# A change to a kernel

A Trainium2 kernel in Tile. Each change is traced through the code before it is run; then its result is given, and at the end why.

## The inputs

From the reference program:

~~~python
D_MODEL = 2048
BATCH = 1
SEQ = 128
DEPTH = 1
DEC_BATCH = 1
DEC_SEQ = 256
PAST_LEN = 128
GRID_W = 64
HEAD_DIM = 128
W_A = D_MODEL // 4
W_B = D_MODEL // 4
W_C = D_MODEL // 4
W_D = D_MODEL // 4
N_HEADS_A = W_A // HEAD_DIM
N_HEADS_B = W_B // HEAD_DIM
N_GROUPS_D = 4
GROUP_D = W_D // N_GROUPS_D
POOL_WINDOWS = (2, 4, 8, 16)
CHUNK_A = 64
CHUNK_B = 128
CONV_W = 3
D_FF = 5632
EPS = 1e-6
SPLIT_SIZES = (W_A,) * 5 + (W_B,) * 2 + (W_C,) * 3 + (W_D,)
D_IN = sum(SPLIT_SIZES)
SPLIT_POINTS = [int(v) for v in np.cumsum(SPLIT_SIZES)[:-1]]
kernel_name = 'hymba_style_diffusion_hgrn2_sgu_conv_pool_step'
_first_inputs = setup_inputs
_narrow_inputs = setup_inputs
~~~

The reference program's inputs, by name, type and shape:

~~~text
x_prompt: float32 [1, 128, 2048]
x_sample: float32 [1, 256, 2048]
c: float32 [1, 2048]
state_hgrn: float32 [1, 1, 2, 4, 128, 128]
c_ctx: float32 [2048]
w_ada: float32 [1, 2048, 12288]
b_ada: float32 [1, 12288]
norm_mix: float32 [1, 2048]
norm_ffn: float32 [1, 2048]
w_in: float32 [1, 2048, 5632]
lb_logits: float32 [1, 2, 512]
hgrn_norm: float32 [1, 512]
sgu_norm: float32 [1, 512]
w_sgu: float32 [1, 4, 128, 128]
b_sgu: float32 [1, 4, 128]
w_conv_c: float32 [1, 3, 512]
w_pool: float32 [1, 4, 128, 128]
pool_scale: float32 [1, 512]
w_out: float32 [1, 2048, 2048]
w_up: float32 [1, 2048, 11264]
w_conv_ffn: float32 [1, 3, 11264]
w_down: float32 [1, 5632, 2048]
norm_final: float32 [2048]
~~~

## The kernel

This version passes the check below. Parts that the changes do not touch are left out, as marked.

~~~python
import numpy as np
import concourse.bass as bass
import concourse.tile as tile
from concourse import mybir
from concourse._compat import with_exitstack
F32 = mybir.dt.float32
F32R = mybir.dt.float32r
U8 = mybir.dt.uint8
AF = mybir.ActivationFunctionType
ALU = mybir.AluOpType
PSUM = bass.MemoryType.PSUM
P = 128
D = 2048
KD = D // P
T = 384
TP = 128
TS = 256
NG = 3
D_FF = 5632
GRID_W = 64
EPS = 1e-6
RANGES = ((0, TP, 0), (TP, T, 1))
WINDOWS = (2, 4, 8, 16)
LEVELS = (1, 2, 4, 8, 16, 32, 64)
PAD = 8
PW = PAD + TP + 2 * PAD + TS + PAD
OFF = (PAD, PAD + TP + 2 * PAD)
W_V, W_GBV, W_U, W_DX, W_CC, W_CH, W_CB, W_H0 = range(8)
N_WIN = 11
DUOS = ((W_V, W_GBV), (W_U, W_DX))
ROUNDS = ((0, 2), (2, 6), (6, 16))
ADA_PE = ((3, (0, 1)), (4, (0,)))
ADA_LAST = (4, (1,))
ADA_DVE = ((2, (0, 1, 2, 3)), (5, (0, 1, 2, 3)))
START = ((), ((1,), (2,)), ((3, 4), (5, 6), (7,)))
WARM = (6, 8)
START_DVE = (3,)
PE_PER_DVE = 1.0
RATE2 = 1.1
PARTS = ((0, 16), (16, 14), (30, 14))
SMALLS = (
    ("c", 32), ("norm_mix", 16), ("norm_ffn", 16), ("norm_final", 16), ("b_ada", 96),
    ("hgrn_norm", 4), ("sgu_norm", 4), ("pool_scale", 4), ("lb", 8),
    ("wcc", 12), ("wcf", 264),
)
T_DMA = 1.46
TABLES = (AF.Silu, AF.Sigmoid, AF.Gelu_apprx_tanh, AF.Exp, AF.Sqrt)
T_MM = 0.165
T_MM512 = 0.218
class Engine:
    def __init__(self, eng, pipe, key, fixed, slow, fast, quick):
        self._e, self._p, self._k = eng, pipe, key
        self._f, self._s, self._q, self._quick = fixed, slow, fast, quick
    table = None
    def __getattr__(self, name):
        f = getattr(self._e, name)
        if name == "dma_start":
            return f
        rate = self._q if name in self._quick else self._s
        def call(*args, **kw):
            out = kw["out"] if "out" in kw else args[0]
            n = 1
            for d in out.shape[1:]:
                n *= d
            cost = self._f + rate * n
            if name == "activation":
                cost += 0.09 * any(not isinstance(kw.get(x, 0.0), float) for x in ("scale", "bias"))
                func = kw.get("func", args[2])
                if func in TABLES and func != self.table:
                    self.table, cost = func, cost + 1.28
            self._p.book(self._k, cost)
            return f(*args, **kw)
        return call
class Pipe:
    def __init__(self, nc, pools, look_dma, look_split, backlog):
        self.nc = nc
        self.V = Engine(nc.vector, self, "d", 0.075, 1.04e-3, 0.52e-3, ("tensor_copy", "tensor_scalar"))
        self.S = Engine(nc.scalar, self, "a", 0.1, 0.83e-3, 0.83e-3, ())
        self.pools = pools
        self.LD, self.LS = look_dma, look_split
        self.backlog = backlog
        self.chunks = []
        self.threads = []
        self.now = 0.0
        self.clock = {"d": 0.0, "a": 0.0, "q": 12.0}
        self.end = 0.0
    def add(self, **chunk):
        self.chunks.append(chunk)
    def book(self, key, cost):
        self.clock[key] = max(self.clock[key], self.now) + cost
        self.end = max(self.end, self.clock[key])
    def dma(self, c):
        raw = self.pools["raw" if c.get("spare") is None else "spare"].tile([P, 1024], F32, tag="raw", name="raw")
        self.nc.sync.dma_start(raw, c["src"])
        c["raw"] = raw
        self.clock["q"] = max(self.clock["q"], self.now) + T_DMA
        c["there"] = self.clock["q"] + 2.0
    def split(self, c):
        if not c.get("split", True):
            return 0
        def gen():
            c["hi"] = self.pools["hi"].tile([P, 1024], F32R, tag="hi", name="whi")
            c["lo"] = self.pools["lo"].tile([P, 1024], F32R, tag="lo", name="wlo")
            self.S.copy(c["hi"], c["raw"])
            yield
            self.V.tensor_sub(c["lo"], c["raw"], c["hi"].bitcast(F32))
# ... lines 107 to 111 left out
    hold = True
    def spawn(self, gen, delay=0.0):
        self.threads.append([gen, self.clock[delay] + 0.1 if isinstance(delay, str) else self.now + delay])
    def start(self, gen):
        self.spawn(gen)
        self.step(self.threads[-1])
    def step(self, th):
        self.end = self.now
        try:
            wait = next(th[0])
        except StopIteration:
            self.threads.remove(th)
            if th[0] in self.splits:
                self.splits.remove(th[0])
            return False
        th[1] = self.clock[wait] + 0.1 if isinstance(wait, str) else max(self.end, self.now) + (wait or 0.1)
        return True
    def run_threads(self):
        for th in list(self.threads):
            own = th[0] in self.splits
            if own and self.hold:
                continue
            while th in self.threads and th[1] <= self.now and (own or max(self.clock["d"], self.clock["a"]) - self.now < self.backlog):
                self.step(th)
    def finish(self, gen=None):
        while True:
            left = [th for th in self.threads if gen is None or th[0] is gen]
            if not left:
                return
            for th in left:
                while self.step(th):
                    pass
    def run(self):
# ... lines 145 to 148 left out
        for i in range(-1, n):
            while loaded < n:
                if "early" in self.chunks[loaded]:
                    loaded += 1
                    continue
                first = self.chunks[loaded].get("spare")
                if first is not None and i < first:
                    break
                if first is None and sum(c.get("spare") is None for c in self.chunks[i + 1:loaded]) >= self.LD:
                    break
                self.dma(self.chunks[loaded])
                loaded += 1
            while nxt < loaded and ahead < self.LS + (i >= 0):
                ahead += self.split(self.chunks[nxt])
                nxt += 1
            if i < 0:
                continue
            c = self.chunks[i]
            ahead -= c.get("split", True)
            if c.get("pre"):
                c["pre"]()
            if self.now < c["there"]:
                self.now = c["there"]
                self.run_threads()
            if c.get("gen"):
                self.finish(c["gen"])
            for cost in c["mm"](c):
                self.now += cost
                self.run_threads()
            self.chunks[i] = c = {"spare": c.get("spare")}
@with_exitstack
def trunk(ctx, tc, a, o):
    nc = tc.nc
    const = ctx.enter_context(tc.tile_pool(name="const", bufs=1))
    wp = ctx.enter_context(tc.tile_pool(name="wp", bufs=1))
    sp = ctx.enter_context(tc.tile_pool(name="sp", bufs=20))
    hp = ctx.enter_context(tc.tile_pool(name="hp", bufs=1))
    tmp = ctx.enter_context(tc.tile_pool(name="tmp", bufs=2))
    psa = ctx.enter_context(tc.tile_pool(name="psa", bufs=4, space=PSUM))
    psm = ctx.enter_context(tc.tile_pool(name="psm", bufs=4, space=PSUM))
    class WPool:
        def __init__(self, bufs):
            self.bufs = bufs
        def tile(self, *args, **kw):
            return wp.tile(*args, bufs=self.bufs, **kw)
    class Spare:
        def tile(self, shape, dtype, tag, name):
            return sp.tile(shape, dtype, tag="s", name=name)
    pipe = Pipe(nc, {"spare": Spare(), "raw": WPool(5), "hi": WPool(3), "lo": WPool(3)}, 5, 2, 2.5)
    V, S, G, PE, SY = pipe.V, pipe.S, nc.gpsimd, nc.tensor, nc.sync
    def slot(name, dtype=F32, shape=(P, 4, T)):
        return sp.tile(list(shape), dtype, tag="s", name=name)
    def row_tile(name):
        return tmp.tile([P, T], F32, name=name, tag="t", bufs=3)
    def wide(name):
        return hp.tile([P, 512], F32, name=name, tag="v2", bufs=4)
    def pair(name):
        return hp.tile([P, 2, T], F32, name=name, tag="kq", bufs=6)
    def acc(name):
        return psa.tile([P, 512], F32, tag="acc", name=name)
    def misc(name):
        return psm.tile([P, 512], F32, tag="m", name=name)
    def pe(cost, out, *args, **kw):
        PE.matmul(out, *args, **kw)
        pipe.now += cost
    n_small = sum(n for _, n in SMALLS)
    x = [slot(f"x{i}") for i in range(4)]
    sm = const.tile([P, n_small], F32, name="sm")
    posr = const.tile([P, 32], F32, name="posr")
    pos = wide("pos")
    misc_c = const.tile([P, 2 * P], F32, name="misc_c")
    def load_x(i, t, q):
        q.dma_start(t, a["xT"][i * 512:(i + 1) * 512].rearrange("(k p) t -> p k t", p=P))
# ... lines 222 to 232 left out
    at, off = {}, 0
    for name, n in SMALLS:
        at[name] = sm[:, off:off + n]
# ... lines 236 to 240 left out
    eps = const.tile([P, 1], F32, name="eps")
    G.memset(eps, EPS)
    warm = const.tile([P, 1], F32, name="warm")
    mhalf = const.tile([P, 4], F32, name="mhalf")
    G.memset(mhalf, -0.5)
    masks = const.tile([P, 8, P], U8, name="masks")
    mix = {}
    sqacc = const.tile([P, T], F32, name="sqacc")
    mods = const.tile([P, 6, KD, 2], F32, name="mods")
    def late_constants():
        lower_bounds()
        for i in range(2):
            m = wide("mload")
            G.dma_start(m, a["masks"][:, 512 * i:512 * (i + 1)])
            V.tensor_copy(masks[:, 4 * i:4 * i + 4].rearrange("p l t -> p (l t)"), m)
    def mixer_weights():
        t = slot("mixw", shape=(P, 12, P))
        mix["wsT"], mix["wpl"], mix["bsg"] = t[:, 0:4], t[:, 4:8], t[:, 8:12]
        G.dma_start(mix["wsT"], a["w_sguT"].rearrange("h s p -> s h p"))
        G.dma_start(mix["wpl"], a["w_pool"].rearrange("g i o -> i g o"))
        G.dma_start(mix["bsg"], a["b_sgu"].rearrange("(o n) -> o n", o=1).to_broadcast([P, 512]).rearrange("q (h p) -> q h p", h=4))
    def mixer_state():
        mix["st0"] = slot("st0", shape=(P, 8, P))
        G.dma_start(mix["st0"], a["state"].rearrange("d h k v -> k (d h) v"))
    lb8 = at["lb"]
    lbt = const.tile([P, 4, 8], F32, name="lbt")
    lb, omlb = lbt[:, 0], lbt[:, 1]
    def lower_bounds():
        V.tensor_max(lbt[:, 0], lb8, lb8)
        V.tensor_sub(lbt[:, 1], lb8, lbt[:, 0])
        S.activation(lbt[:, 2], lbt[:, 1], AF.Exp)
        V.reciprocal(lbt[:, 3], lbt[:, 2])
        V.tensor_mul(lbt[:, 2], lbt[:, 2], lbt[:, 3])
        V.tensor_sub(lb, lbt[:, 2], lbt[:, 2])
        V.tensor_scalar(out=omlb, in0=lb, scalar1=-1.0, scalar2=1.0, op0=ALU.mult, op1=ALU.add)
    pick = const.tile([P, 64], F32, name="pick")
    G.memset(pick, 0.0)
    G.memset(pick[:, 31:32], 1.0)
    svp = const.tile([P, 64], F32, name="svp")
# ... lines 280 to 283 left out
    def mean_square_rows(ps, sq):
        for g in range(NG):
            pe(0.21, ps[:, g:g + 1], sq[:, g * P:(g + 1) * P], one1, start=True, stop=True)
    def rstd_of(ps, n, count, name):
        r = tmp.tile([P, n], F32, name=f"{name}_r")
        V.tensor_scalar(out=r, in0=ps[:, 0:n], scalar1=1.0 / count, scalar2=EPS, op0=ALU.mult, op1=ALU.add)
        q = tmp.tile([P, n], F32, name=f"{name}_q")
        G.tensor_tensor(out=q, in0=r, in1=mhalf[:, 0:n], op=ALU.pow)
        return q
    def diags(q):
        out = []
        for g in range(NG):
            dg = tmp.tile([P, P], F32, name="dg", bufs=3)
            V.tensor_scalar(out=dg, in0=ident, scalar1=q[:, g:g + 1], scalar2=None, op0=ALU.mult)
            out.append(dg)
        return out
    def broadcast_rows(dst, dgs):
        for g in range(NG):
            pe(0.22, dst[:, g * P:(g + 1) * P], ones, dgs[g], start=True, stop=True)
    bc1 = tmp.tile([P, T], F32, name="bc1", bufs=1)
    def add_pos(xt, i, pos, posr):
        lat = xt[:, :, TP:T].rearrange("p k (r c) -> p k r c", c=GRID_W)
        if i < 2:
            add = posr[:, 16 * i:16 * i + 16].rearrange("p (k c) -> p k c", c=4).unsqueeze(3).to_broadcast([P, 4, 4, GRID_W])
        else:
            add = pos[:, 256 * (i - 2):256 * (i - 1)].rearrange("p (k c) -> p k c", c=GRID_W).unsqueeze(2).to_broadcast([P, 4, 4, GRID_W])
        for k in range(4):
            V.tensor_add(lat[:, k], lat[:, k], add[:, k])
    n1 = {}
    def input_squares(i):
        add_pos(x[i], i, pos, posr)
        n1[i] = slot("sq0")
        for k in range(0, 4, 2):
            S.activation(n1[i][:, k:k + 2], x[i][:, k:k + 2], AF.Square)
    def keep_warm(n):
        ps = misc("ps_warm")
        for _ in range(n):
            PE.matmul(ps[:, 0:2 * P], ident, misc_c, start=True, stop=True)
    def input_pairs(i):
        V.tensor_add(n1[i][:, 0:2], n1[i][:, 0:2], n1[i][:, 2:4])
    def input_sums(i):
        if i == 0:
            n1["ps"] = misc("ps_n1")
        for k in range(2):
            PE.matmul(n1["ps"][:, 0:T], ones, n1[i][:, k], start=i == 0 and k == 0, stop=i == 3 and k == 1)
    def input_norm():
        v1 = row_tile("v1")
        S.activation(v1, n1["ps"][:, 0:T], AF.Sqrt, bias=eps, scale=1.0 / D)
        V.reciprocal(bc1, v1)
    def columns(ps, n, place):
        tr = tmp.tile([P, 8, 32], F32, name="tr")
        V.transpose(tr[:, 0:n].rearrange("p j c -> p (j c)"), ps[:, 0:32 * n])
        j0 = 0
        for i, k0, m in place:
            dst = mods[:, i, k0:k0 + m]
            V.tensor_add(dst, tr[:, j0:j0 + m, 0:2], b_ada[:, i, k0:k0 + m].unsqueeze(2).to_broadcast([P, m, 2]))
            if i in (1, 4):
                nm = at["norm_mix" if i == 1 else "norm_ffn"][:, k0:k0 + m]
                V.scalar_tensor_tensor(out=dst, in0=dst, scalar=1.0, in1=nm.unsqueeze(2).to_broadcast([P, m, 2]), op0=ALU.add, op1=ALU.mult)
            j0 += m
    ada_ps = {}
    def ada_pe(src, key, k0, nk, place, then=None):
        w = 256 // nk
        def mm(c):
            if k0 == 0:
                ada_ps[key] = misc("ps_ada")
            ps = ada_ps[key]
            raw = c["raw"].rearrange("p (k s n) -> p k s n", k=nk, s=4)
            for k in range(k0, k0 + nk):
                for s in range(4):
                    PE.matmul(ps[32 * s:32 * s + 32, 0:w], svp[:, 2 * k:2 * k + 32], raw[:, k - k0, s], start=k == 0, stop=k == KD - 1, tile_position=(0, 32 * s))
                yield 0.07 + w * 0.00167
            if k0 + nk == KD:
                def later():
                    columns(ada_ps.pop(key), w // 32, place)
                    yield
                    if then:
                        then()
                pipe.spawn(later(), 0.2)
        return dict(src=src, mm=mm, split=False)
    def ada_mod_pe(i, halves=(0, 1)):
        return [ada_pe(a["w_ada_pe"][i - 2, h, k], (i, h), k, 1, [(i, 8 * h, 8)]) for h in halves for k in range(KD)]
    ada_acc, pending, ada_done = {}, [], {}
    def ada_dve(src, key, k2, place, then=None):
        def mm(c):
            raw = c["raw"].rearrange("p (k n) -> p k n", k=2)
            if k2 == 0:
                while len(pending) > 1:
                    pipe.finish(pending.pop(0))
                ada_acc[key] = [wide("aacc0"), wide("aacc1")]
            t = ada_acc[key]
            for kk in range(2):
                k = 2 * k2 + kk
                for v in range(2):
                    if k == 0:
                        V.tensor_scalar(out=t[v], in0=raw[:, kk], scalar1=sv[:, k, v:v + 1], scalar2=None, op0=ALU.mult)
                    else:
                        V.scalar_tensor_tensor(out=t[v], in0=raw[:, kk], scalar=sv[:, k, v:v + 1], in1=t[v], op0=ALU.mult, op1=ALU.add)
            if k2 == 7:
                def later():
                    ps = misc("ps_mod")
                    for v in range(2):
                        for s in range(4):
                            PE.matmul(ps[32 * s:32 * s + 32, 0:P], pick[:, 31 - v:63 - v], t[v][:, s * P:(s + 1) * P], start=v == 0, stop=v == 1, tile_position=(0, 32 * s))
                    pipe.now += 0.56
                    yield 0.4
                    columns(ps, 4, place)
                    yield
                    if then:
                        then()
                pending.append(later())
                ada_done[key] = pending[-1]
                pipe.spawn(pending[-1], "d")
            yield 0.0
        return dict(src=src, mm=mm, split=False)
    def ada_mod_dve(i, q4s):
        return [ada_dve(a["w_ada_dve"][i - 2, q4, k2], (i, q4), k2, [(i, 4 * q4, 4)]) for q4 in q4s for k2 in range(8)]
    def mm_a(out, wh, wl, xh, xl, first, last):
        PE.matmul(out, wh, xh, start=first, stop=False)
        PE.matmul(out, wh, xl, start=False, stop=False)
        PE.matmul(out, wl, xh, start=False, stop=last)
    def mm_b(out, xh, xl, wh, wl, first, last):
        PE.matmul(out, xh, wh, start=first, stop=False)
        PE.matmul(out, xh, wl, start=False, stop=False)
        PE.matmul(out, xl, wh, start=False, stop=last)
    def split_affine(src, hi, lo, A, B, bc):
        t = row_tile("ht")
        V.tensor_mul(t, src, bc)
        yield
        for t0, t1, v in RANGES:
            S.activation(t[:, t0:t1], t[:, t0:t1], AF.Identity, scale=A[:, v:v + 1], bias=B[:, v:v + 1])
        S.copy(hi, t)
        yield
        V.tensor_sub(lo, t, hi.bitcast(F32))
    hh, hl = [None] * 4, [None] * 4
    def h_slots(i, name):
        hh[i] = slot(f"{name}h{i}", F32R)
        hl[i] = slot(f"{name}l{i}", F32R)
    h_done, h_queue, h_workers = set(), [], []
    def h_worker():
        while h_queue:
            yield from h_make(h_queue.pop(0))
        h_workers.pop()
    def h_make(j):
        if j % 4 == 0:
            h_slots(j // 4, "h")
        parts = split_affine(x[j // 4][:, j % 4], hh[j // 4][:, j % 4], hl[j // 4][:, j % 4], mods[:, 1, j], mods[:, 0, j], bc1)
        if j == 0:
            yield next(parts)
            pipe.hold = False
            pipe.finish(pipe.splits[0])
        yield from parts
        h_done.add(j)
    z = {}
    yh, yl = [None] * 4, [None] * 4
    def y_slots(i):
        yh[i] = slot(f"yh{i}", F32R)
        yl[i] = slot(f"yl{i}", F32R)
    def need_h(n):
        while not all(k in h_done for k in range(n)):
            for th in list(pipe.threads):
                if th in pipe.threads and th[0] not in pipe.splits:
                    pipe.step(th)
    def win_shape(grp):
        return (NG, 512) if grp in (W_V, W_GBV) else (4, T)
    def win_product(grp, out, m, k, hi, lo, first, last):
        w = slice(m * P, (m + 1) * P)
        xh, xl = hh[k // 4][:, k % 4], hl[k // 4][:, k % 4]
        if grp in (W_V, W_GBV):
            mm_b(out, xh[:, w], xl[:, w], hi, lo, first, last)
            return 3 * T_MM512
        mm_a(out[:, 0:T], hi[:, w], lo[:, w], xh, xl, first, last)
        return 3 * T_MM
    def win_duo(i, k):
        def mm(c):
            need_h(k + 1)
            for n, grp in enumerate(DUOS[i]):
                n_acc, width = win_shape(grp)
                if k == 0:
                    z[grp] = slot(f"z{grp}", shape=(P, n_acc, width))
                for m in range(n_acc):
                    t = acc("acc0")
                    s = slice(512 * n, 512 * n + 512)
                    yield win_product(grp, t, m, k, c["hi"][:, s], c["lo"][:, s], True, True)
                    (ev_add if k else ev_first)(z[grp], m, t[:, 0:width])
        return dict(src=a["w_in_1"][i, k], mm=mm)
    def win_group(grp, rnd, evac):
        k_lo, k_hi = ROUNDS[rnd]
        n_acc, width = win_shape(grp)
        accs = []
        out = []
        for k0 in range(k_lo, k_hi, 2):
            def pre(k0=k0):
                if rnd < 2 or grp == 0:
                    need_h(k0 + 2)
                if rnd == 2 and k0 == k_lo:
                    if grp == 0:
                        mixer_weights()
                    if grp == W_CC:
                        late_constants()
                    if grp == W_CB:
                        mixer_state()
            def mm(c, k0=k0):
                if k0 == k_lo:
                    accs.extend(acc(f"acc{m}") for m in range(n_acc))
                    if rnd == 0:
                        z[grp] = slot(f"z{grp}", shape=(P, n_acc, width))
                hi = c["hi"].rearrange("p (k n) -> p k n", k=2)
                lo = c["lo"].rearrange("p (k n) -> p k n", k=2)
                for m in range(n_acc):
                    for kk in range(2):
                        yield win_product(grp, accs[m], m, k0 + kk, hi[:, kk], lo[:, kk], k0 + kk == k_lo, k0 + kk == k_hi - 1)
                    if k0 + 2 == k_hi:
                        evac(z[grp], m, accs[m][:, 0:width])
            out.append(dict(src=a["w_in"][grp, k0 // 2], mm=mm, pre=pre))
        return out
    def ev_first(zt, m, t):
        S.copy(zt[:, m], t)
    def ev_add(zt, m, t):
        V.tensor_add(zt[:, m], t, zt[:, m])
    def ev_gbv(zt, m, t):
        ev_add(zt, m, t)
        if m == NG - 1:
            pipe.spawn(sgu_norm(zt), "d")
    def sgu_norm(zt):
        ms = tmp.tile([P, 4], F32, name="ms")
        for g in range(NG):
            S.activation(zt[:, g], zt[:, g], AF.Gelu_apprx_tanh)
            yield False
        for g in range(NG):
            S.activation(wide("junk"), zt[:, g], AF.Square, accum_out=ms[:, g:g + 1])
            yield False
        yield "a"
        q = rstd_of(ms, NG, 512, "sg")
        yield 0.9
        for g in range(NG):
            S.activation(zt[:, g], zt[:, g], AF.Copy, scale=q[:, g:g + 1])
            yield False
    def ev_u(zt, m, t):
        ev_add(zt, m, t)
        if m == 3:
            pipe.spawn(sgu(zt), "d")
    def sgu(u):
        for h in range(4):
            S.activation(u[:, h], u[:, h], AF.Gelu_apprx_tanh)
            yield False
        gb = z.pop(W_GBV)
        for h in range(4):
            ps = misc("ps_sgu")
            for g in range(NG):
                pe(0.22, ps[:, g * P:(g + 1) * P], gb[:, g, h * P:(h + 1) * P], mix["wsT"][:, h], start=True, stop=True)
            yield
            t = row_tile("sgt").rearrange("p (g t) -> p g t", g=NG)
            V.scalar_tensor_tensor(out=t, in0=ps[:, 0:T].rearrange("p (g t) -> p g t", g=NG), scalar=at["sgu_norm"][:, h:h + 1],
                                   in1=mix["bsg"][:, h].unsqueeze(1).to_broadcast([P, NG, P]), op0=ALU.mult, op1=ALU.add)
            V.tensor_mul(u[:, h], t.rearrange("p g t -> p (g t)"), u[:, h])
            yield
    def ev_dx(zt, m, t):
        ev_add(zt, m, t)
        if m == 3:
            pipe.spawn(pool(z.pop(W_DX)), "d")
    def pool(d):
        inv = slot("inv")
        G.dma_start(inv.rearrange("p m t -> p (m t)"), a["invcnt"].rearrange("(o n) -> o n", o=1).to_broadcast([P, 4 * T]))
        yield 3.0
        y_slots(3)
        for m in range(4):
            w = WINDOWS[m]
            pad = wide("padx")
            G.memset(pad[:, 0:PW], 0.0)
            for (t0, t1, v) in RANGES:
                S.copy(pad[:, OFF[v]:OFF[v] + t1 - t0], d[:, m, t0:t1])
            yield
            cur, nxt, step = pad, wide("pads"), 1
            while step < w:
                n = PW - 2 * step + 1
                V.tensor_add(nxt[:, 0:n], cur[:, 0:n], cur[:, step:step + n])
                cur, nxt, step = nxt, cur, 2 * step
                yield
            for (t0, t1, v) in RANGES:
                s0 = OFF[v] - w // 2
                V.tensor_mul(nxt[:, t0:t1], cur[:, s0:s0 + t1 - t0], inv[:, m, t0:t1])
            V.tensor_sub(d[:, m], nxt[:, 0:T], d[:, m])
            yield
            ps = misc("ps_pool")
            pe(0.65, ps[:, 0:T], mix["wpl"][:, m], d[:, m], start=True, stop=True)
            sc = at["pool_scale"][:, m:m + 1]
            S.activation(yh[3][:, m], ps[:, 0:T], AF.Identity, scale=sc)
            yield
            V.scalar_tensor_tensor(out=yl[3][:, m], in0=ps[:, 0:T], scalar=sc, in1=yh[3][:, m].bitcast(F32), op0=ALU.mult, op1=ALU.subtract)
            yield
    def conv3(dst, src, w, m):
        for (t0, t1, v) in RANGES:
            V.scalar_tensor_tensor(out=dst[:, t0 + 1:t1], in0=src[:, t0:t1 - 1], scalar=w[:, m, 0:1], in1=dst[:, t0 + 1:t1], op0=ALU.mult, op1=ALU.add)
            V.scalar_tensor_tensor(out=dst[:, t0:t1 - 1], in0=src[:, t0 + 1:t1], scalar=w[:, m, 2:3], in1=dst[:, t0:t1 - 1], op0=ALU.mult, op1=ALU.add)
    def ev_ch(zt, m, t):
        ev_add(zt, m, t)
        V.tensor_mul(z[W_CC][:, m], z[W_CC][:, m], zt[:, m])
        S.activation(zt[:, m], z[W_CC][:, m], AF.Copy, scale=wcc[:, m, 1:2])
        if m == 3:
            pipe.spawn(conv(z[W_CC], zt), "a")
    def conv(cc, yc):
        for m in range(4):
            conv3(yc[:, m], cc[:, m], wcc, m)
            yield
        z.pop(W_CC)
    def ev_cb(zt, m, t):
        ev_add(zt, m, t)
        if m == 3:
            def mul():
                yc = z[W_CH]
                for m in range(4):
                    V.tensor_mul(yc[:, m], yc[:, m], zt[:, m])
                    yield
                z.pop(W_CB)
            pipe.spawn(mul(), "d")
    def ev_head(zt, m, t, hd):
        ev_add(zt, m, t)
        if m == 3:
            pipe.spawn(hgrn(zt, hd), "d")
    so = o["state"]
    def hgrn(zt, hd):
        z.pop(W_H0 + hd)
        vt, st0 = z[W_V], mix["st0"]
        Q, F, B = zt[:, 0], zt[:, 1], zt[:, 2]
        for d, y in enumerate((F, B)):
            S.activation(y, y, AF.Sigmoid)
        yield False
        for d, y in enumerate((F, B)):
            c = 4 * d + hd
            S.activation(y, y, AF.Identity, scale=omlb[:, c:c + 1], bias=lb[:, c:c + 1])
        S.activation(zt[:, 3], zt[:, 3], AF.Silu)
        yield
        wk = slot("hw")
        Vf, Vb, Uf, Ub = wk[:, 0], wk[:, 1], wk[:, 2], wk[:, 3]
        kq = pair("kq")
        KM, QM = kq[:, 0], kq[:, 1]
        S.activation(Vf, F, AF.Copy, scale=-1.0, bias=1.0)
# ... lines 622 to 628 left out
        def products(km, qm):
            ps = misc("ps_sc")
            for g in range(NG):
                s = slice(g * P, (g + 1) * P)
                pe(0.22, ps[:, s], km[:, s], qm[:, s], start=True, stop=True)
            return ps
        def merge(ps, lev):
            V.copy_predicated(sc, masks[:, lev].unsqueeze(1).to_broadcast([P, NG, P]), ps[:, 0:T].rearrange("p (g t) -> p g t", g=NG))
        def halves(ap, b):
            v = ap.rearrange("p (n two b) -> p n two b", two=2, b=b)
            return v[:, :, 0], v[:, :, 1]
# ... lines 640 to 713 left out
        V.tensor_sub(yl[0][:, hd], osb, yh[0][:, hd].bitcast(F32))
    def merge_streams(main, side, rate):
        due, side = 0.0, list(side)
        for c in main:
            pipe.add(**c)
            due += rate
            while due >= 1.0 and side:
                pipe.add(**side.pop(0))
                due -= 1.0
        return side
    def rounds(rnd, evac):
        if rnd:
            return [c for g in range(N_WIN) for c in win_group(g, rnd, evac)]
        out = [c for g in range(N_WIN) if g not in sum(DUOS, ()) for c in win_group(g, rnd, evac)]
        out.insert(1, win_duo(0, 1))
        out.insert(3, win_duo(1, 1))
        return out
    def make_h(js):
        h_queue.extend(js)
        for _ in range(min(2 - len(h_workers), len(js))):
            h_workers.append(1)
            pipe.spawn(h_worker())
    def ada_first(j):
        place = [(0, j, 1), (1, j, 1)]
        return [dict(ada_pe(a["w_ada_0"][j, k4], (0, -j), 4 * k4, 4, place, lambda: make_h((j,))), spare=-1) for k4 in range(4)]
    def ada_start(j2):
        def then():
            make_h((2 * j2, 2 * j2 + 1))
        place = [(0, 2 * j2, 2), (1, 2 * j2, 2)]
        if j2 in START_DVE:
            return [ada_dve(a["w_ada_1"][j2 - 1, k2], (0, j2), k2, place, then) for k2 in range(8)]
        return [ada_pe(a["w_ada_1"][j2 - 1, k2], (0, j2), 2 * k2, 2, place, then) for k2 in range(8)]
    for rnd, (k0, k1) in enumerate(ROUNDS):
        ada = [c for j2s in START[rnd] for cs in zip(*[ada_start(j2) for j2 in j2s]) for c in cs]
        if rnd == 0:
            t0, t1, d0, d1 = ada_first(0), ada_first(1), win_duo(0, 0), win_duo(1, 0)
            for i, c in enumerate(t0 + [d0, t1[0], d1] + t1[1:]):
                c["early"] = i
            side = t0 + [d0] + t1 + [d1]
        else:
            main = rounds(rnd - 1, ev_first if rnd == 1 else ev_add)
            side = merge_streams(main, ada, len(ada) / (len(main) - 1.0))
        for c in side:
            pipe.add(**c)
    evs = {W_V: ev_add, W_GBV: ev_gbv, W_U: ev_u, W_DX: ev_dx, W_CC: ev_add, W_CH: ev_ch, W_CB: ev_cb}
    last = []
    for g in range(N_WIN):
        last += win_group(g, 2, evs.get(g) or (lambda zt, m, t, hd=g - W_H0: ev_head(zt, m, t, hd)))
    side_dve = [c for i, q4s in ADA_DVE if i == 2 for c in ada_mod_dve(i, q4s)]
    side_pe = [c for i, hs in ADA_PE for c in ada_mod_pe(i, hs)]
    mixed, due = [], 0.0
    while side_dve or side_pe:
        if side_dve:
            mixed.append(side_dve.pop(0))
        due += PE_PER_DVE
        while due >= 1.0 and side_pe:
            mixed.append(side_pe.pop(0))
            due -= 1.0
        if not side_dve:
            mixed += side_pe
            side_pe = []
    side2 = merge_streams(last, mixed, RATE2)
    x2, sq_left, FF = [None] * 4, [], {}
    def load_pos():
        P2["pos"] = wide("pos2")
        G.dma_start(P2["pos"], a["pos_c"].rearrange("p k c -> p (k c)"))
    P2 = {}
    def x_pos(i):
        add_pos(x2[i], i, P2["pos"], posr)
        yield
    def residual(t, m, gi):
        pipe.finish(ada_done[gi, m // 4])
        if gi == 2:
            pipe.finish(P2[m // 4])
        for t0, t1, v in RANGES:
            V.scalar_tensor_tensor(out=x2[m // 4][:, m % 4, t0:t1], in0=t[:, t0:t1], scalar=mods[:, gi, m, v:v + 1],
                                   in1=x2[m // 4][:, m % 4, t0:t1], op0=ALU.mult, op1=ALU.add)
    def squares(m):
        def gen():
            xt = x2[m // 4][:, m % 4]
            if m == 0:
                S.activation(sqacc, xt, AF.Square)
                return
            sq = row_tile("sq")
            S.activation(sq, xt, AF.Square)
            yield
            V.tensor_add(sqacc, sqacc, sq)
            sq_left.pop()
        if m:
            sq_left.append(m)
        pipe.spawn(gen(), "d")
    def split_y(i, src):
        y_slots(i)
        for m in range(4):
            S.copy(yh[i][:, m], src[:, m])
            yield
            V.tensor_sub(yl[i][:, m], src[:, m], yh[i][:, m].bitcast(F32))
    def wout_group(q4, ks, first, last):
        accs = []
        out = []
        for n, k0 in enumerate(ks):
            def pre(n=n):
                if first and q4 == 0:
                    if n == 0:
                        for i, src in ((2, W_CH), (1, W_U)):
                            P2["y", i] = split_y(i, z.pop(src))
                            pipe.spawn(P2["y", i])
                        load_pos()
                    if n in (2, 4):
                        pipe.finish(P2["y", 3 - n // 2])
                if first and n == 2:
                    x2[q4] = slot(f"xr{q4}")
                    load_x(q4, x2[q4], G)
                    P2[q4] = x_pos(q4)
                    pipe.spawn(P2[q4], 6.0)
                if last and q4 == 0 and n == 0:
                    pipe.finish()
                    z.pop(W_V)
            def mm(c, n=n, k0=k0):
                if n == 0:
                    accs.extend(acc(f"acc{m}") for m in range(4))
                hi = c["hi"].rearrange("p (k n) -> p k n", k=2)
                lo = c["lo"].rearrange("p (k n) -> p k n", k=2)
                for m in range(4):
                    w = slice(m * P, (m + 1) * P)
                    for kk in range(2):
                        k = k0 + kk
                        mm_a(accs[m][:, 0:T], hi[:, kk, w], lo[:, kk, w], yh[k // 4][:, k % 4], yl[k // 4][:, k % 4],
                             n == 0 and kk == 0, n == len(ks) - 1 and kk == 1)
                        yield 3 * T_MM
                    if n == len(ks) - 1:
                        residual(accs[m], 4 * q4 + m, 2)
                        if last:
                            squares(4 * q4 + m)
            out.append(dict(src=a["w_out"][q4, k0 // 2], mm=mm, pre=pre))
        return out
    main = [c for q4 in range(4) for c in wout_group(q4, (12, 14, 8, 10, 4, 6), True, False)]
    side2 = merge_streams(main, side2, len(side2) / 22.0)
    for c in side2:
        pipe.add(**c)
    room = len(pipe.chunks)
    for q4 in range(4):
        for c in wout_group(q4, (0, 2), False, True):
            pipe.add(**c)
    last_mm = pipe.chunks[-1]["mm"]
    def then_norm(c):
        yield from last_mm(c)
        FF["norm"] = norm_h2()
        pipe.spawn(FF["norm"])
    pipe.chunks[-1]["mm"] = then_norm
    for c in ada_mod_pe(*ADA_LAST):
        pipe.add(**dict(c, spare=room))
    gh, gl = {}, {}
    def norm_rows():
        while sq_left:
            yield 0.3
        ps = misc("ps_n2")
# ... lines 871 to 881 left out
    def norm_h2():
        h_done.clear()
        yield from norm_rows()
        bc_ps, bc = FF["bc"]
        def rest(k0):
            for k in range(k0, KD, 2):
                if hh2[k // 4] is None:
                    h_slots(k // 4, "h2")
                    hh2[k // 4] = True
                yield from split_affine(x2[k // 4][:, k % 4], hh[k // 4][:, k % 4], hl[k // 4][:, k % 4], mods[:, 4, k], mods[:, 3, k], bc_ps[:, 0:T] if k < 2 else bc)
                h_done.add(k)
        hh2 = [None] * 4
        for k0 in range(2):
            pipe.spawn(rest(k0))
    def g_slots(n):
        for i in range((n + 3) // 4):
            gh[i] = slot(f"gh{i}", F32R)
            gl[i] = slot(f"gl{i}", F32R)
    def up_group(part, i):
        b0, kb = PARTS[part][0] + 2 * i, 2 * i
        accs = []
        out = []
        for k2 in range(8):
            def pre(k2=k2):
                if k2 == 0 and i == 0:
                    if part == 0:
                        pipe.finish(FF["norm"])
                    g_slots(PARTS[part][1])
                if part == 0 and i == 0:
                    need_h(min(2 * k2 + 4, KD))
            def mm(c, k2=k2):
                if k2 == 0:
                    accs.extend([acc("acc0"), None, acc("acc2"), None])
                    accs[1], accs[3] = acc("acc1"), misc("acc3")
                hi = c["hi"].rearrange("p (k n) -> p k n", k=2)
                lo = c["lo"].rearrange("p (k n) -> p k n", k=2)
                for m in (0, 2, 1, 3):
                    w = slice(m * P, (m + 1) * P)
                    for kk in range(2):
                        k = 2 * k2 + kk
                        mm_a(accs[m][:, 0:T], hi[:, kk, w], lo[:, kk, w], hh[k // 4][:, k % 4], hl[k // 4][:, k % 4], k == 0, k == KD - 1)
                        yield 3 * T_MM
                    if k2 == 7 and m >= 2:
                        pipe.start(glu(accs[m - 2][:, 0:T], accs[m][:, 0:T], b0 + m - 2, kb + m - 2))
            out.append(dict(src=a["w_up"][b0 // 2, k2], mm=mm, pre=pre))
        return out
    def glu(av, ag, blk, kb):
# ... lines 929 to 945 left out
        yield
    def down_group(part, q4):
        b0, n = PARTS[part]
        accs = []
        out = []
        for k2 in range(n // 2):
            def pre(k2=k2):
                if q4 == 0 and k2 == n // 2 - 1:
                    pipe.finish()
            def mm(c, k2=k2):
                if k2 == 0:
                    accs.extend(acc(f"acc{m}") for m in range(4))
                hi = c["hi"].rearrange("p (k n) -> p k n", k=2)
                lo = c["lo"].rearrange("p (k n) -> p k n", k=2)
                for m in range(4):
                    w = slice(m * P, (m + 1) * P)
                    for kk in range(2):
                        k = 2 * k2 + kk
                        mm_a(accs[m][:, 0:T], hi[:, kk, w], lo[:, kk, w], gh[k // 4][:, k % 4], gl[k // 4][:, k % 4], k == 0, k == n - 1)
                        yield 3 * T_MM
                    if k2 == n // 2 - 1:
                        residual(accs[m], 4 * q4 + m, 5)
                        if part == len(PARTS) - 1:
                            squares(4 * q4 + m)
            out.append(dict(src=a["w_down"][q4, b0 // 2 + k2], mm=mm, pre=pre))
        return out
    g2 = [c for i, q4s in ADA_DVE if i == 5 for c in ada_mod_dve(i, q4s)]
    for part, (b0, n) in enumerate(PARTS):
        ups = [c for i in range(n // 2) for c in up_group(part, i)]
        if part == 0:
            for c in ups[:8]:
                pipe.add(**c)
            ups = ups[8:]
        g2 = merge_streams(ups, g2, 0.6)
        for q4 in range(4):
            for c in down_group(part, q4):
                pipe.add(**c)
    keep_warm(WARM[0])
    for i in range(4):
# ... lines 985 to 990 left out
    input_norm()
    pipe.chunks[4]["pre"] = lambda: (keep_warm(WARM[1]), need_h(1))
    pipe.run()
    pipe.finish()
    for _ in norm_rows():
        pass
    bc_ps, bc = FF["bc"]
    for m in range(KD):
        xt = x2[m // 4][:, m % 4]
        V.scalar_tensor_tensor(out=xt, in0=xt, scalar=at["norm_final"][:, m:m + 1], in1=bc_ps[:, 0:T] if m == 0 else bc, op0=ALU.mult, op1=ALU.mult)
        if m % 2 == 1:
            SY.dma_start(o["yT"][(m - 1) * P:(m + 1) * P].rearrange("(k p) t -> p k t", p=P), x2[m // 4][:, m % 4 - 1:m % 4 + 1])
# ... lines 1003 to 1011 left out
    masks = np.zeros((P, 8, P), f32)
# ... lines 1013 to 1025 left out
    def tiles(v):
        return np.ascontiguousarray(v.reshape(8, P, -1).transpose(1, 0, 2))
    return {"pos_r": tiles(pr), "pos_c": tiles(pc), "masks": masks.reshape(P, 8 * P), "invcnt": inv.reshape(-1), "misc": mi}
def _chunks(w, nk, cols):
    k = w.shape[0] // P
    out = []
    for cs in cols:
        g = np.concatenate([w[:, c0:c1] for c0, c1 in cs], 1)
        out.append(g.reshape(k // nk, nk, P, -1).transpose(0, 2, 1, 3).reshape(k // nk, P, -1))
    return np.stack(out)
def _weights(i):
    def cut(n, width, base=0):
        return [[(base + c, base + c + width)] for c in range(0, n, width)]
    def strips(nk, cols, tiles):
        c = _chunks(wa, nk, cols)
        return c.reshape(*c.shape[:3], nk, tiles, 4, 32).swapaxes(4, 5).reshape(c.shape)
# ... lines 1042 to 1058 left out
    def col(v):
        v = np.asarray(v).reshape(-1)
        return v.reshape(-1, P).T
    xT = np.concatenate([np.asarray(i["x_prompt"])[0], np.asarray(i["x_sample"])[0]], 0).T
    cc = np.stack([np.asarray(i["c_ctx"]), np.asarray(i["c"])[0]], -1)
    parts = {
        "c": cc.reshape(KD, P, 2).transpose(1, 0, 2).reshape(P, 32),
        "norm_mix": col(i["norm_mix"]), "norm_ffn": col(i["norm_ffn"]), "norm_final": col(i["norm_final"]),
        "b_ada": col(i["b_ada"]), "hgrn_norm": col(i["hgrn_norm"]), "sgu_norm": col(i["sgu_norm"]),
        "pool_scale": col(i["pool_scale"]), "lb": col(i["lb_logits"]),
        "wcc": np.asarray(i["w_conv_c"])[0].reshape(3, 4, P).transpose(2, 1, 0).reshape(P, 12),
# ... lines 1070 to 1082 left out
def kernel(**inputs):
# ... lines 1084 to 1087 left out
    ins = {n: nc.dram_tensor(f"in_{n}", v.shape, mybir.dt.from_np(v.dtype), kind="ExternalInput").ap() for n, v in arrays.items()}
    outs = {
        "yT": nc.dram_tensor("out_yT", (D, T), F32, kind="ExternalOutput").ap(),
        "state": nc.dram_tensor("out_state", (2, 4, P, P), F32, kind="ExternalOutput").ap(),
# ... lines 1092 to 1100 left out
~~~

## The check

Each version is built for the chip and then run in the instruction-level simulator with its race detector on. The run must end, and the outputs must be finite and agree with the reference within bounds. A version can fail by a data race, a semaphore race, a deadlock, NaN or inf, wrong values, a read of memory that it has not written, or a refusal by the build. The simulator fills memory that was never written with NaN and refuses most reads of bytes that still belong to an earlier tile. Tile gives a tile its slot at its first write; tiles of one tag take their slots in the order in which the code first writes them, while other ready work may be reordered; a deadlock over slots is found when the kernel is built. The race detector takes semaphore waits and drains, with what follows from them, as order. Queue order serves between TensorE's matmuls and transposes, except in the row-tile case below; on another engine it does not order a compute instruction's write after an earlier compute instruction's read, whatever the distance. It also counts as data races, when nothing orders them, two engines on one PSUM bank and 32-partition quadrant, reads included; two matmuls from different row tiles of one tiling mode into one bank and quadrant; and two Pool instructions in which different Q7 cores both read or both write the same 16 partitions, the cores being counted from each operand's start partition. A wait on an engine's compute instruction covers its earlier compute instructions. Most reads of SBUF or PSUM bytes last written under another tensor's name are refused, padding included.

## Change 1, to the kernel above

~~~diff
--- before.py
+++ after.py
@@ -28,15 +28,15 @@
 W_V, W_GBV, W_U, W_DX, W_CC, W_CH, W_CB, W_H0 = range(8)
 N_WIN = 11
 DUOS = ((W_V, W_GBV), (W_U, W_DX))
+ORDER = (W_V, W_GBV, W_U, W_H0, W_H0 + 1, W_H0 + 2, W_H0 + 3, W_DX, W_CC, W_CH, W_CB)
+LOADS = {W_V: "sgu", W_GBV: "masks", W_U: "state"}
 ROUNDS = ((0, 2), (2, 6), (6, 16))
-ADA_PE = ((3, (0, 1)), (4, (0,)))
+SIDES = ((True, 2, (0, 1, 2, 3), 1.0, 0.6), (False, 3, (0, 1), 1.0, 0.6), (False, 4, (0,), 55.0, 0.6))
 ADA_LAST = (4, (1,))
-ADA_DVE = ((2, (0, 1, 2, 3)), (5, (0, 1, 2, 3)))
+ROOM = 79
 START = ((), ((1,), (2,)), ((3, 4), (5, 6), (7,)))
 WARM = (6, 8)
 START_DVE = (3,)
-PE_PER_DVE = 1.0
-RATE2 = 1.1
 PARTS = ((0, 16), (16, 14), (30, 14))
 SMALLS = (
     ("c", 32), ("norm_mix", 16), ("norm_ffn", 16), ("norm_final", 16), ("b_ada", 96),
@@ -181,7 +181,7 @@
     nc = tc.nc
     const = ctx.enter_context(tc.tile_pool(name="const", bufs=1))
     wp = ctx.enter_context(tc.tile_pool(name="wp", bufs=1))
-    sp = ctx.enter_context(tc.tile_pool(name="sp", bufs=20))
+    sp = ctx.enter_context(tc.tile_pool(name="sp", bufs=21))
     hp = ctx.enter_context(tc.tile_pool(name="hp", bufs=1))
     tmp = ctx.enter_context(tc.tile_pool(name="tmp", bufs=2))
     psa = ctx.enter_context(tc.tile_pool(name="psa", bufs=4, space=PSUM))
@@ -203,7 +203,7 @@
     def wide(name):
         return hp.tile([P, 512], F32, name=name, tag="v2", bufs=4)
     def pair(name):
-        return hp.tile([P, 2, T], F32, name=name, tag="kq", bufs=6)
+        return hp.tile([P, 2, T], F32, name=name, tag="kq", bufs=4)
     def acc(name):
         return psa.tile([P, 512], F32, tag="acc", name=name)
     def misc(name):
@@ -255,12 +255,13 @@
             V.tensor_copy(masks[:, 4 * i:4 * i + 4].rearrange("p l t -> p (l t)"), m)
     def mixer_weights():
         t = slot("mixw", shape=(P, 12, P))
-        mix["wsT"], mix["wpl"], mix["bsg"] = t[:, 0:4], t[:, 4:8], t[:, 8:12]
+        mix["wsT"], mix["bsg"] = t[:, 0:4], t[:, 8:12]
         G.dma_start(mix["wsT"], a["w_sguT"].rearrange("h s p -> s h p"))
-        G.dma_start(mix["wpl"], a["w_pool"].rearrange("g i o -> i g o"))
         G.dma_start(mix["bsg"], a["b_sgu"].rearrange("(o n) -> o n", o=1).to_broadcast([P, 512]).rearrange("q (h p) -> q h p", h=4))
     def mixer_state():
-        mix["st0"] = slot("st0", shape=(P, 8, P))
+        t = slot("st0", shape=(P, 12, P))
+        mix["st0"], mix["wpl"] = t[:, 0:8], t[:, 8:12]
+        G.dma_start(mix["wpl"], a["w_pool"].rearrange("g i o -> i g o"))
         G.dma_start(mix["st0"], a["state"].rearrange("d h k v -> k (d h) v"))
     lb8 = at["lb"]
     lbt = const.tile([P, 4, 8], F32, name="lbt")
@@ -370,7 +371,7 @@
             if k2 == 0:
                 while len(pending) > 1:
                     pipe.finish(pending.pop(0))
-                ada_acc[key] = [wide("aacc0"), wide("aacc1")]
+                ada_acc[key] = [wide("aacc") for v in range(2)]
             t = ada_acc[key]
             for kk in range(2):
                 k = 2 * k2 + kk
@@ -435,6 +436,7 @@
         yield from parts
         h_done.add(j)
     z = {}
+    mixers = {}
     yh, yl = [None] * 4, [None] * 4
     def y_slots(i):
         yh[i] = slot(f"yh{i}", F32R)
@@ -476,13 +478,8 @@
             def pre(k0=k0):
                 if rnd < 2 or grp == 0:
                     need_h(k0 + 2)
-                if rnd == 2 and k0 == k_lo:
-                    if grp == 0:
-                        mixer_weights()
-                    if grp == W_CC:
-                        late_constants()
-                    if grp == W_CB:
-                        mixer_state()
+                if rnd == 2 and k0 == k_lo and grp in LOADS:
+                    dict(sgu=mixer_weights, masks=late_constants, state=mixer_state)[LOADS[grp]]()
             def mm(c, k0=k0):
                 if k0 == k_lo:
                     accs.extend(acc(f"acc{m}") for m in range(n_acc))
@@ -541,7 +538,8 @@
     def ev_dx(zt, m, t):
         ev_add(zt, m, t)
         if m == 3:
-            pipe.spawn(pool(z.pop(W_DX)), "d")
+            mixers["d"] = pool(z.pop(W_DX))
+            pipe.spawn(mixers["d"], "d")
     def pool(d):
         inv = slot("inv")
         G.dma_start(inv.rearrange("p m t -> p (m t)"), a["invcnt"].rearrange("(o n) -> o n", o=1).to_broadcast([P, 4 * T]))
@@ -581,7 +579,8 @@
         V.tensor_mul(z[W_CC][:, m], z[W_CC][:, m], zt[:, m])
         S.activation(zt[:, m], z[W_CC][:, m], AF.Copy, scale=wcc[:, m, 1:2])
         if m == 3:
-            pipe.spawn(conv(z[W_CC], zt), "a")
+            mixers["conv"] = conv(z[W_CC], zt)
+            pipe.spawn(mixers["conv"], "a")
     def conv(cc, yc):
         for m in range(4):
             conv3(yc[:, m], cc[:, m], wcc, m)
@@ -591,16 +590,20 @@
         ev_add(zt, m, t)
         if m == 3:
             def mul():
+                pipe.finish(mixers["conv"])
                 yc = z[W_CH]
                 for m in range(4):
                     V.tensor_mul(yc[:, m], yc[:, m], zt[:, m])
                     yield
                 z.pop(W_CB)
-            pipe.spawn(mul(), "d")
+                yield from split_y(2, z.pop(W_CH))
+            mixers["c"] = mul()
+            pipe.spawn(mixers["c"], "d")
     def ev_head(zt, m, t, hd):
         ev_add(zt, m, t)
         if m == 3:
-            pipe.spawn(hgrn(zt, hd), "d")
+            mixers[hd] = hgrn(zt, hd)
+            pipe.spawn(mixers[hd], "d")
     so = o["state"]
     def hgrn(zt, hd):
         z.pop(W_H0 + hd)
@@ -757,22 +760,8 @@
             pipe.add(**c)
     evs = {W_V: ev_add, W_GBV: ev_gbv, W_U: ev_u, W_DX: ev_dx, W_CC: ev_add, W_CH: ev_ch, W_CB: ev_cb}
     last = []
-    for g in range(N_WIN):
+    for g in ORDER:
         last += win_group(g, 2, evs.get(g) or (lambda zt, m, t, hd=g - W_H0: ev_head(zt, m, t, hd)))
-    side_dve = [c for i, q4s in ADA_DVE if i == 2 for c in ada_mod_dve(i, q4s)]
-    side_pe = [c for i, hs in ADA_PE for c in ada_mod_pe(i, hs)]
-    mixed, due = [], 0.0
-    while side_dve or side_pe:
-        if side_dve:
-            mixed.append(side_dve.pop(0))
-        due += PE_PER_DVE
-        while due >= 1.0 and side_pe:
-            mixed.append(side_pe.pop(0))
-            due -= 1.0
-        if not side_dve:
-            mixed += side_pe
-            side_pe = []
-    side2 = merge_streams(last, mixed, RATE2)
     x2, sq_left, FF = [None] * 4, [], {}
     def load_pos():
         P2["pos"] = wide("pos2")
@@ -808,27 +797,25 @@
             S.copy(yh[i][:, m], src[:, m])
             yield
             V.tensor_sub(yl[i][:, m], src[:, m], yh[i][:, m].bitcast(F32))
-    def wout_group(q4, ks, first, last):
+    def wout_group(q4, ks):
         accs = []
         out = []
         for n, k0 in enumerate(ks):
             def pre(n=n):
-                if first and q4 == 0:
+                if q4 == 0:
                     if n == 0:
-                        for i, src in ((2, W_CH), (1, W_U)):
-                            P2["y", i] = split_y(i, z.pop(src))
-                            pipe.spawn(P2["y", i])
+                        mixers["b"] = split_y(1, z.pop(W_U))
+                        pipe.spawn(mixers["b"])
                         load_pos()
-                    if n in (2, 4):
-                        pipe.finish(P2["y", 3 - n // 2])
-                if first and n == 2:
+                    for i in ((0, 1, 2, 3) if k0 == 0 else ("?bcd"[k0 // 4],)):
+                        pipe.finish(mixers[i])
+                    if k0 == 0:
+                        z.pop(W_V)
+                if n == 2:
                     x2[q4] = slot(f"xr{q4}")
                     load_x(q4, x2[q4], G)
                     P2[q4] = x_pos(q4)
                     pipe.spawn(P2[q4], 6.0)
-                if last and q4 == 0 and n == 0:
-                    pipe.finish()
-                    z.pop(W_V)
             def mm(c, n=n, k0=k0):
                 if n == 0:
                     accs.extend(acc(f"acc{m}") for m in range(4))
@@ -843,18 +830,21 @@
                         yield 3 * T_MM
                     if n == len(ks) - 1:
                         residual(accs[m], 4 * q4 + m, 2)
-                        if last:
-                            squares(4 * q4 + m)
+                        squares(4 * q4 + m)
             out.append(dict(src=a["w_out"][q4, k0 // 2], mm=mm, pre=pre))
         return out
-    main = [c for q4 in range(4) for c in wout_group(q4, (12, 14, 8, 10, 4, 6), True, False)]
-    side2 = merge_streams(main, side2, len(side2) / 22.0)
-    for c in side2:
+    main = last + [c for q4 in range(4) for c in wout_group(q4, (12, 14, 0, 2, 4, 6, 8, 10))]
+    sides = [[ada_mod_dve if dve else ada_mod_pe, i, parts, start, rate] for dve, i, parts, start, rate in SIDES]
+    sides = [[make(i, parts), start, rate] for make, i, parts, start, rate in sides]
+    for n, c in enumerate(main):
+        if n == ROOM:
+            room = len(pipe.chunks)
         pipe.add(**c)
-    room = len(pipe.chunks)
-    for q4 in range(4):
-        for c in wout_group(q4, (0, 2), False, True):
-            pipe.add(**c)
+        for side in sides:
+            while side[0] and n + 1 >= side[1]:
+                pipe.add(**side[0].pop(0))
+                side[1] += 1.0 / side[2]
+    assert not any(side[0] for side in sides)
     last_mm = pipe.chunks[-1]["mm"]
     def then_norm(c):
         yield from last_mm(c)
@@ -969,7 +959,7 @@
                             squares(4 * q4 + m)
             out.append(dict(src=a["w_down"][q4, b0 // 2 + k2], mm=mm, pre=pre))
         return out
-    g2 = [c for i, q4s in ADA_DVE if i == 5 for c in ada_mod_dve(i, q4s)]
+    g2 = ada_mod_dve(5, (0, 1, 2, 3))
     for part, (b0, n) in enumerate(PARTS):
         ups = [c for i in range(n // 2) for c in up_group(part, i)]
         if part == 0:
~~~

### Trace

1. The hunks in order.
- Constants: `ORDER` puts the four heads before W_DX, W_CC, W_CH, W_CB. `LOADS`, `SIDES` and `ROOM = 79` are new.
- Pool `sp` (tag "s") goes from 20 to 21 slots, and tag "kq" from 6 to 4.
- `wpl` moves from the "mixw" slot to the "st0" slot, which becomes (P, 12, P).
- The tiles in `ada_acc` are renamed; they are the same two "v2" tiles.
- The dict `mixers` is new. `pre` loads through `LOADS`.
- `ev_dx`, `ev_ch`, `ev_cb` and `ev_head` record their generators. `mul` finishes conv and runs `split_y(2, ...)`.
- `wout_group` becomes one pass over ks (12, 14, 0, 2, 4, 6, 8, 10) with per-mixer finishes; the global `pipe.finish()` goes.
- A new interleave of the side streams, and `g2` taken directly.

2. Space. A slot is 4×384×4 = 6144 bytes, so `sp` gains 6144. A pair is 2×384×4 = 3072 bytes, so "kq" loses 6144. The net is zero. The new st0 tile is 12×128×4 = 6144 bytes and does not enlarge the slot.

3. Loads before first use. `mixer_weights` runs at W_V, `late_constants` at W_GBV and `mixer_state` at W_U. The first `hgrn` is spawned at the end of W_H0, the fourth group, so masks, `lb`, `omlb` and `st0` are written earlier. `pool` reads `mix["wpl"]` after W_DX, later still. Columns 4:8 of "mixw" are no longer written, and `sgu` reads only `wsT` (0:4) and `bsg` (8:12).

4. Side streams. `last` has 11×5 = 55 chunks and wout 4×8 = 32, so `main` has 87 and n runs to 86.
- Stream 1 has 4×8 = 32 chunks, and chunk j is added when n+1 ≥ 1 + j/0.6. The last, j = 31, needs 52.7, which gives n = 52.
- Stream 2 has 2×16 = 32 chunks and ends at the same place.
- Stream 3 has 16 chunks, from n = 54 to 55 + 25 = 80, which gives n = 79 or 80 with rounding.
The assert holds, and `room` is set at n = 79. The first `residual(..., 2)` is at n = 62, after every `ada_done[2, q4]` exists.

5. Mixer keys. The index `"?bcd"[k0 // 4]` gives "d" for k0 = 12 and 14, "b" for 4 and 6, "c" for 8 and 10. For k0 = 2 it gives `k0 // 4 = 0`, the character "?". The line reads `for i in ((0, 1, 2, 3) if k0 == 0 else ("?bcd"[k0 // 4],)):` followed by `pipe.finish(mixers[i])`. In the old code k0 = 2 had no such lookup. Is `mixers["?"]` ever set? The assignments are "d", "conv", "c", "b" and the head numbers 0 to 3. No line sets "?", and `mixers = {}` is a plain dict.

6. Is that line reached with k0 = 2? The calls to `pre` for q4 = 0, by hand:
- n = 0, k0 = 12: spawns "b", loads pos, finishes `mixers["d"]`, set at the end of W_DX.
- n = 1, k0 = 14: "d" again; no thread is left and `finish` returns.
- n = 2, k0 = 0: finishes heads 0 to 3, pops W_V, loads `x2[0]`.
- n = 3, k0 = 2 as the loop intends: lookup of "?".
That list assumes each `pre` sees its own k0. The signature decides this, and it is `def pre(n=n):`, while `mm` has `def mm(c, n=n, k0=k0):`.

7. Correction to steps 5 and 6. `pre` does not bind `k0`. It reads the variable of the enclosing `wout_group`, and `pre` is called from `pipe.run()`, after the loop over `ks` has ended. Every call therefore sees the last value, k0 = 10. The test `k0 == 0` is never true, and the index is always `10 // 4 = 2`, key "c". The "?" lookup does not happen, and `z.pop(W_V)` is skipped; popping only drops a Python reference.

8. The calls again with k0 = 10. At n = 0, `mixers["c"]` was set by `ev_cb` at m = 3 in the last chunk of W_CB (main index 54), so the key exists. `finish` runs `mul`, which finishes conv, multiplies, and runs `split_y(2, ...)`; `yh[2]` and `yl[2]` are traced in full. `finish` loops `while self.step(th)` on the "c" thread, and the nested `finish(mixers["conv"])` removes only the conv thread. The calls at n = 1 to 7 find nothing left. No call forces "d", "b" or the heads, so their tracing depends on `run_threads` and the modelled clock, gated by `max(clock["d"], clock["a"]) - now < backlog`.

9. Do the unforced threads finish before their first reader is traced? A main chunk books 8×3×0.165 = 3.96.
- `yh[3]`, `yl[3]` are read at n = 55 (k = 12, 13). `pool` is spawned at n = 39, 15 chunks or about 60 units earlier. It has a 3.0 wait and about 4×4 + (1+2+3+4) = 26 short steps.
- `yh[0]`, `yl[0]` are read at n = 57. Head 3 is spawned at n = 34, about 22 chunks or 90 units earlier. Most of `hgrn` is left out, so its length cannot be counted. The old order left it 24 chunks plus a forced finish.
- `yh[1]` is read at n = 59 (k = 4, 5) and n = 60 (k = 6, 7). `split_y(1)` is spawned at n = 55 and has five steps of about 0.5 each. The forced "c" books roughly 8×0.47 on Vector, which is drained within two chunks, and stream 1's Vector work ended at n = 52.
If a thread lagged, `mm_a` would read an unwritten column of a slot, or index `None`. The margins of 60, 90 and 16 units make this unlikely.

10. `z.pop(W_U)` at n = 55 copies `u`, which `sgu` finalises; it was spawned at n = 14. `squares(0)` writes `sqacc` first at q4 = 0, m = 0, and each group now runs `residual` once over all 16 k. The flags `n == 0 and kk == 0` and `n == len(ks) - 1 and kk == 1` open and close one group per bank. `P2[q4]` is set at n = 2 and finished in `residual`.

11. Slots. Heads are spawned about 20 units apart, plus side chunks, with four "kq" tiles. Tag "v2" has 4 slots, and heads overlap the two `aacc` tiles. "pos2" is first written at n = 55, after stream 1's last `aacc` pair, and `pool` takes two per m. Tag "m" has 4 banks. Streams 1 and 2 end groups near n = 26 and 52; stream 2 holds one bank throughout, stream 3 one from n = 54. A tile's release needs only readers, and a cycle arises if a reader sits behind a blocked first write on the same queue. Interleaved threads make that possible, but the printed lines do not show one. In tag "s", the spare raws start at `room`, when W_V, the head tiles, inv and mixw are dead.

12. Weighing. No fault is certain on the printed lines. The riskiest new access is the read of `yh[0]`, `yl[0]` and `yh[1]` by `mm_a` without a forced finish. It is closed by `self.run_threads()` after each matmul cost, over the margins of step 9. Next in rank is a slot cycle on "kq" or "v2", possible but not shown. The forecast is a pass, with a deadlock as the main alternative.

Verdict before the run: it passes the check (chance of passing: 62 in 100).

### Result

The version deadlocked.

~~~text
DeadlockException: Deadlock detected!
Tile inv_4170 (needed by I-4171, InstDMACopy from kernel.py::545) is waiting for a slot of tag 's' of pool 'sp' (bufs=21); all of that tag's slots are held by hh1_972, hh2_1441, hh3_1954, hl1_973, hl2_1442, hl3_1955, hw_3309, hw_3642, hw_3928, st0_2531, yh0_4055, yl0_4056, z0_281, z10_946, z2_384, z3_415, z4_447, z5_563, z6_688, z8_824, z9_883.
Tile raw_4471 (needed by I-4472, InstDMACopy from kernel.py::94) is waiting for a slot of tag 'raw' (without tag= or offset=, a tile's tag is its name) of pool 'wp' (bufs=5); all of that tag's slots are held by raw_4241, raw_4293, raw_4299, raw_4305, raw_4381.
If the tiles on a line above must be live at the same time, raise bufs= for their tag or give some of them another tag.
  line 1083, in kernel: with tile.TileContext(nc) as tc, tc.manual_schedule():
~~~

## Trying a fix

The message says that `inv` waits on tag "s" with all 21 slots held: six h tiles still read by W_DX to W_CB, z0, z2 to z6, st0, yh0 and yl0 make 15, and heads 1 to 3 hold z8 to z10 and three `hw`. The new `ORDER` spawns `pool` right after the heads, so `inv` is placed before they end; their remaining work likely sits behind pool's on the queues. The raw line follows from that stall. `pool` needs three slots, so heads 1 and 2 must end first: 17 held, then 20. A clocked wait in `pool` keeps the order and avoids a forced drain of three open heads. Step 7's unbound `k0` must be mended too, with the "?" key, since the later pool needs its finish.

~~~diff
--- before.py
+++ after.py
@@ -542,4 +542,6 @@
             pipe.spawn(mixers["d"], "d")
     def pool(d):
+        while any(th[0] in (mixers[0], mixers[1], mixers[2]) for th in pipe.threads):
+            yield 0.3
         inv = slot("inv")
         G.dma_start(inv.rearrange("p m t -> p (m t)"), a["invcnt"].rearrange("(o n) -> o n", o=1).to_broadcast([P, 4 * T]))
@@ -802,12 +804,13 @@
         out = []
         for n, k0 in enumerate(ks):
-            def pre(n=n):
+            def pre(n=n, k0=k0):
                 if q4 == 0:
                     if n == 0:
                         mixers["b"] = split_y(1, z.pop(W_U))
                         pipe.spawn(mixers["b"])
+                    for i in (0, 1, 2, 3) + (("bcd"[k0 // 4 - 1],) if k0 >= 4 else ()):
+                        pipe.finish(mixers[i])
+                    if n == 0:
                         load_pos()
-                    for i in ((0, 1, 2, 3) if k0 == 0 else ("?bcd"[k0 // 4],)):
-                        pipe.finish(mixers[i])
                     if k0 == 0:
                         z.pop(W_V)
~~~

Heads 0 to 2 are traced to their end before `inv`, so 17 slots are live and `inv`, yh3 and yl3 make 20 of 21. At the first w_out chunk the heads are finished before "d", so the waiting loop ends, and "pos2" takes its slot after pool is done with tag "v2". The risk left is the four "kq" slots or the four "m" banks under three interleaved heads, whose bodies are partly left out and which this deadlock may have hidden. Chance of passing: 62 in 100.

The patched version deadlocked.

~~~text
DeadlockException: Deadlock detected!
Tile xr3_6184 (needed by I-6185, InstDMACopy from kernel.py::221) is waiting for a slot of tag 's' of pool 'sp' (bufs=21); all of that tag's slots are held by raw_6152, raw_6154, raw_6156, raw_6158, raw_6160, raw_6162, raw_6164, raw_6166, raw_6168, raw_6170, raw_6172, raw_6174, raw_6176, raw_6178, raw_6180, raw_6182, xr0_5236, xr1_5558, xr2_5849, yh2_5341, yl2_5342.
Tile raw_6309 (needed by I-6310, InstDMACopy from kernel.py::94) is waiting for a slot of tag 'raw' (without tag= or offset=, a tile's tag is its name) of pool 'wp' (bufs=5); all of that tag's slots are held by raw_6141, raw_6150, raw_6215, raw_6249, raw_6279.
If the tiles on a line above must be live at the same time, raise bufs= for their tag or give some of them another tag.
  line 1086, in kernel: with tile.TileContext(nc) as tc, tc.manual_schedule():
~~~

### A second try, on top of the first

The first fault is gone: `inv` no longer waits, and what it hid now shows. The message lists 16 raws, xr0, xr1, xr2, yh2 and yl2, in all 21 slots, with xr3 waiting. The raws are the spares of `ADA_LAST`. `ROOM = 79` opens them three main chunks before `n == 2` of `q4 == 3`, main index 55 + 24 + 2 = 81, which first writes xr3. Nine chunks run from `room`, so five of look-ahead load the spares at the top of chunk 81, just before its `pre`. Their readers follow w_out, whose remaining splits sit behind the work on xr3. The spares must come after xr3, and `run` loads before `pre`, so 81 would still fail: `ROOM` has to be 82. Before change 1 every x2 was placed before `room`.

~~~diff
--- before.py
+++ after.py
@@ -34,5 +34,5 @@
 SIDES = ((True, 2, (0, 1, 2, 3), 1.0, 0.6), (False, 3, (0, 1), 1.0, 0.6), (False, 4, (0,), 55.0, 0.6))
 ADA_LAST = (4, (1,))
-ROOM = 79
+ROOM = 82
 START = ((), ((1,), (2,)), ((3, 4), (5, 6), (7,)))
 WARM = (6, 8)
~~~

With 82 the `pre` of chunk 81 writes xr3 first. Then four xr tiles and 16 spares make 20 of 21; spares that wait for y tiles block only the sync queue, where the remaining w_out loads already stand ahead of them. The y readers need none of the spares. The h2 tiles wait for the spares' matmuls, as in the kernel before the change. What stays open is a fault further on or a race in left-out lines. Chance of passing: 77 in 100.

The patched version passed the check.

The last run confirms that `ROOM = 82` removes the second fault; the patched version was not run on a chip. The two tries together cure both. Given up: `pool`'s overlap with heads 0 to 2, the overlap of the heads with the first two w_out chunks, and earlier spare loads. That the heads' remaining work stood behind `pool`'s on the queues rests partly on lines of `hgrn` that are left out; the message names the holders of the slots, not the queues. The `k0` and `load_pos()` hunks are not proven.

- "three main chunks before": two, plus a side chunk.
- "has to be 82": 83 also follows xr3.

## Why change 1 failed

A first write needs a free slot, and the work that frees the slot must not itself wait for that write, be it through data, through an engine's queue or through the order of first writes in a tag; both deadlock messages are this rule at work. Work that is merely traced later may still free the slot, as the last reads of the y tiles do for the spares. Under `tc.manual_schedule()` each engine issues its instructions in the order in which the kernel wrote them, so one instruction that waits on a blocked tile holds back all that follow it on its engine.

Before change 1, `pool` ran before any head held its `hw`, and the x2 tiles all came in the first w_out pass, ahead of `room`.

The second fault adds a rule on look-ahead: `run` loads at the top of an iteration, before that chunk's `pre`. Where the slots do not suffice for both, the spare tiles must therefore be loaded only after the last chunk whose `pre` places a tile of the same tag that the work before the spares' readers needs.

On a chip. The build stops while the instructions are being ordered, so no program exists and nothing reaches a chip.

The trace in hindsight. Step 11 examined tag "s" only where "the spare raws start at `room`", and there it listed dead tiles without counting the 16 spares against the x2 tiles, of which the last is placed after `n == 79`. Step 4 had the place of `room` and the length of `main`. The spares do not start at `room` either: look-ahead first reaches them at chunk 81. Step 11 never counted the tag where `pool` now starts, and step 12 looked for slot cycles only on "kq" and "v2".

The printed `slot(...)` calls give 13 fixed holders at n = 39, plus `inv`, `yh3`, `yl3`, `yh0`, `yl0`: 18. Each running head adds its z and `hw`, so two heads make 22. Heads 2 and 3 had been spawned 10 and 5 chunks earlier.

Step 9 treated lagging heads only as a risk of unwritten reads. Step 11 also leaves out two group ends of stream 1, whose four groups end near n = 12, 25, 39 and 52. Its "A tile's release needs only readers" is too narrow as well: a release depends on every instruction that accesses the tile.

The unbound `k0` of step 7 is real but did not cause either deadlock; the patched version binds it and drops "?".

To carry over. When stages that share one pool tag are reordered, count the live tiles of that tag at each moved first write, including tiles of threads still running, tiles loaded ahead and tiles whose last readers are traced later, and compare the total with `bufs`. Where the total is larger, check that what frees the missing slots can run without the write that waits for them.
